# Loop order of the channel-major projection matmuls whose input tiles arrive one by one, and a tidied signature of the token-major helper

A Trainium2 kernel in raw Bass, reviewed for correctness before it was run.

## The reference

~~~python
import math
import jax, jax.numpy as jnp
from jax import lax
import numpy as np
D_MODEL = 1024
BATCH = 1
SEQ = 1024
DEPTH = 1
CHUNK = 64
N_MEM = 256
EPS = 1e-6
DSA_HEADS = 16
DSA_HEAD_DIM = 64
DSA_KV_RANK = 256
IDX_HEADS = 8
IDX_HEAD_DIM = 64
TOPK_MAX = 256
Q_BLOCK = 128
SWA_HEADS = 16
SWA_KV_HEADS = 2
SWA_HEAD_DIM = 64
SWA_WINDOW = 128
SWA_CHUNKS = SWA_WINDOW // CHUNK
SSM_D_INNER = 1024
SSM_HEAD_DIM = 64
SSM_HEADS = SSM_D_INNER // SSM_HEAD_DIM
SSM_GROUPS = 2
SSM_STATE = 128
SSM_CONV = 4
SSM_CONV_DIM = SSM_D_INNER + 2 * SSM_GROUPS * SSM_STATE
XA_HEADS = 4
XA_HEAD_DIM = D_MODEL // XA_HEADS
D_FF = ((-(-8 * D_MODEL // 3) + 255) // 256) * 256
N_BRANCH = 3
IN_SPLITS = (
    DSA_HEADS * DSA_HEAD_DIM,
    DSA_KV_RANK,
    IDX_HEADS * IDX_HEAD_DIM,
    IDX_HEAD_DIM,
    IDX_HEADS,
    SWA_HEADS * SWA_HEAD_DIM,
    SWA_KV_HEADS * SWA_HEAD_DIM,
    SWA_KV_HEADS * SWA_HEAD_DIM,
    SSM_D_INNER,
    SSM_CONV_DIM,
    SSM_HEADS,
    N_BRANCH * D_MODEL,
)
N_IN = sum(IN_SPLITS)
kernel_name = 'hybrid_dsa_swa_ssd_stream_block'
def _rms(x, w):
    xf = x.astype(jnp.float32)
    y = xf * lax.rsqrt(jnp.mean(xf * xf, axis=-1, keepdims=True) + EPS)
    return (y * w.astype(jnp.float32)).astype(x.dtype)
def _layer_norm(x, w, b):
    xf = x.astype(jnp.float32)
    mu = jnp.mean(xf, axis=-1, keepdims=True)
    var = jnp.mean(jnp.square(xf - mu), axis=-1, keepdims=True)
    y = (xf - mu) * lax.rsqrt(var + EPS)
    return (y * w.astype(jnp.float32) + b.astype(jnp.float32)).astype(x.dtype)
def _split_cols(a, sizes):
    out, o = [], 0
    for sz in sizes:
        out.append(a[..., o:o + sz])
        o += sz
    return out
def dsa_mixer(q, c_kv, iq, ik, iw, kv_norm, w_ukv, q_norm, k_norm, ik_w, ik_b):
    b, s = q.shape[:2]
    q = _rms(q.reshape(b, s, DSA_HEADS, DSA_HEAD_DIM), q_norm)
    kv = _rms(c_kv, kv_norm) @ w_ukv
    k = _rms(kv[..., :DSA_HEAD_DIM], k_norm)
    v = kv[..., DSA_HEAD_DIM:]
    iq = iq.reshape(b, s, IDX_HEADS, IDX_HEAD_DIM)
    ik = _layer_norm(ik, ik_w, ik_b)
    iw = iw.astype(jnp.float32) * (IDX_HEADS ** -0.5 * IDX_HEAD_DIM ** -0.5)
    top_k = min(TOPK_MAX, s // 4)
    n_blk = s // Q_BLOCK
    key_chunk = jnp.arange(s) // CHUNK
    def to_blocks(a):
        return jnp.moveaxis(a.reshape((b, n_blk, Q_BLOCK) + a.shape[2:]), 1, 0)
    def block(args):
        qb, iqb, iwb, q_chunk = args
        rel = jax.nn.relu(jnp.einsum('bqhd,bsd->bqhs', iqb, ik).astype(jnp.float32))
        score = jnp.einsum('bqhs,bqh->bqs', rel, iwb)
        admissible = key_chunk[None, :] <= q_chunk[:, None]
        score = jnp.where(admissible[None], score, -jnp.inf)
        _, idx = lax.top_k(score, top_k)
        valid = key_chunk[idx] <= q_chunk[None, :, None]
        kg = jax.vmap(lambda kk, ii: kk[ii])(k, idx)
        vg = jax.vmap(lambda vv, ii: vv[ii])(v, idx)
        logits = jnp.einsum('bqhd,bqkd->bqhk', qb, kg).astype(jnp.float32) * DSA_HEAD_DIM ** -0.5
        logits = jnp.where(valid[:, :, None, :], logits, -jnp.inf)
        p = jax.nn.softmax(logits, axis=-1).astype(vg.dtype)
        return jnp.einsum('bqhk,bqkd->bqhd', p, vg)
    q_chunks = (jnp.arange(s) // CHUNK).reshape(n_blk, Q_BLOCK)
    out = lax.map(block, (to_blocks(q), to_blocks(iq), to_blocks(iw), q_chunks))
    return jnp.moveaxis(out, 0, 1).reshape(b, s, DSA_HEADS * DSA_HEAD_DIM)
def swa_mixer(q, k, v, q_norm, k_norm, sinks):
    b, s = q.shape[:2]
    n_c = s // CHUNK
    grp = SWA_HEADS // SWA_KV_HEADS
    q = _rms(q.reshape(b, n_c, CHUNK, SWA_KV_HEADS, grp, SWA_HEAD_DIM), q_norm)
    k = _rms(k.reshape(b, n_c, CHUNK, SWA_KV_HEADS, SWA_HEAD_DIM), k_norm)
    v = v.reshape(b, n_c, CHUNK, SWA_KV_HEADS, SWA_HEAD_DIM)
    def band(a):
        parts = [jnp.pad(a, ((0, 0), (j, 0), (0, 0), (0, 0), (0, 0)))[:, :n_c]
                 for j in range(SWA_CHUNKS - 1, -1, -1)]
        return jnp.concatenate(parts, axis=2)
    kw, vw = band(k), band(v)
    lag = jnp.repeat(jnp.arange(SWA_CHUNKS - 1, -1, -1), CHUNK)
    valid = jnp.arange(n_c)[:, None] >= lag[None, :]
    logits = jnp.einsum('bclkgd,bcwkd->bckglw', q, kw).astype(jnp.float32) * SWA_HEAD_DIM ** -0.5
    logits = jnp.where(valid[None, :, None, None, None, :], logits, -jnp.inf)
    sink = jnp.broadcast_to(sinks.astype(jnp.float32).reshape(1, 1, SWA_KV_HEADS, grp, 1, 1),
                            logits.shape[:-1] + (1,))
    p = jax.nn.softmax(jnp.concatenate([logits, sink], axis=-1), axis=-1)[..., :-1].astype(vw.dtype)
    out = jnp.einsum('bckglw,bcwkd->bclkgd', p, vw)
    return out.reshape(b, s, SWA_HEADS * SWA_HEAD_DIM)
def _causal_dwconv(u, w, bias):
    c = u.shape[-1]
    y = lax.conv_general_dilated(u, w[:, None, :].astype(u.dtype), window_strides=(1,),
                                 padding=[(SSM_CONV - 1, 0)],
                                 dimension_numbers=('NWC', 'WIO', 'NWC'),
                                 feature_group_count=c)
    return y + bias.astype(u.dtype)
def _ssd(x, a_dt, bm, cm):
    b, s, h, p = x.shape
    n_c = s // CHUNK
    r = h // SSM_GROUPS
    x = x.reshape(b, n_c, CHUNK, SSM_GROUPS, r, p)
    bm = bm.reshape(b, n_c, CHUNK, SSM_GROUPS, SSM_STATE)
    cm = cm.reshape(b, n_c, CHUNK, SSM_GROUPS, SSM_STATE)
    a = a_dt.reshape(b, n_c, CHUNK, SSM_GROUPS, r).transpose(0, 3, 4, 1, 2)
    a_cum = jnp.cumsum(a, axis=-1)
    tril = jnp.tril(jnp.ones((CHUNK, CHUNK), dtype=bool))
    decay_in = jnp.exp(jnp.where(tril, a_cum[..., :, None] - a_cum[..., None, :], -jnp.inf))
    cb = jnp.einsum('bclgn,bcsgn->bgcls', cm, bm)
    y_diag = jnp.einsum('bgrcls,bcsgrp->bclgrp', cb[:, :, None] * decay_in, x)
    def to_clgr(t):
        return t.transpose(0, 3, 4, 1, 2)
    decay_to_end = to_clgr(jnp.exp(a_cum[..., -1:] - a_cum))
    chunk_states = jnp.einsum('bclgn,bclgrp->bcgrpn', bm, x * decay_to_end[..., None])
    chunk_decay = jnp.exp(a_cum[..., -1])
    def step(state, inp):
        st, dec = inp
        return state * dec[..., None, None] + st, state
    init = jnp.zeros(chunk_states.shape[:1] + chunk_states.shape[2:], x.dtype)
    _, prev = lax.scan(step, init, (jnp.moveaxis(chunk_states, 1, 0), jnp.moveaxis(chunk_decay, -1, 0)))
    y_off = jnp.einsum('bclgn,cbgrpn->bclgrp', cm, prev) * to_clgr(jnp.exp(a_cum))[..., None]
    return (y_diag + y_off).reshape(b, s, h, p)
def mamba2_mixer(z, xbc, dt, conv_w, conv_b, dt_bias, a_log, d_skip, norm_w):
    b, s = z.shape[:2]
    f32 = jnp.float32
    xbc = jax.nn.silu(_causal_dwconv(xbc, conv_w, conv_b))
    gn = SSM_GROUPS * SSM_STATE
    xs = xbc[..., :SSM_D_INNER].reshape(b, s, SSM_HEADS, SSM_HEAD_DIM).astype(f32)
    bm = xbc[..., SSM_D_INNER:SSM_D_INNER + gn].reshape(b, s, SSM_GROUPS, SSM_STATE).astype(f32)
    cm = xbc[..., SSM_D_INNER + gn:].reshape(b, s, SSM_GROUPS, SSM_STATE).astype(f32)
    dt = jax.nn.softplus(dt.astype(f32) + dt_bias.astype(f32))
    a = -jnp.exp(a_log.astype(f32))
    y = _ssd(xs * dt[..., None], dt * a, bm, cm) + xs * d_skip.astype(f32)[:, None]
    y = y.reshape(b, s, SSM_D_INNER) * jax.nn.silu(z.astype(f32))
    y = _rms(y.reshape(b, s, SSM_GROUPS, SSM_D_INNER // SSM_GROUPS),
             norm_w.reshape(SSM_GROUPS, SSM_D_INNER // SSM_GROUPS))
    return y.reshape(b, s, SSM_D_INNER).astype(z.dtype)
def memory_cross_attention(u, m, wq, wkv, q_norm, k_norm, wo):
    b, s = u.shape[:2]
    q = _rms((u @ wq).reshape(b, s, XA_HEADS, XA_HEAD_DIM), q_norm)
    kv = (m @ wkv).reshape(b, m.shape[1], 2, XA_HEADS, XA_HEAD_DIM)
    k = _rms(kv[:, :, 0], k_norm)
    v = kv[:, :, 1]
    logits = jnp.einsum('bshd,bmhd->bhsm', q, k).astype(jnp.float32) * XA_HEAD_DIM ** -0.5
    p = jax.nn.softmax(logits, axis=-1).astype(v.dtype)
    o = jnp.einsum('bhsm,bmhd->bshd', p, v).reshape(b, s, XA_HEADS * XA_HEAD_DIM)
    return o @ wo
def swiglu_ffn(u, w_gate_up, w_down):
    gu = u @ w_gate_up
    return (jax.nn.silu(gu[..., :D_FF]) * gu[..., D_FF:]) @ w_down
def setup_inputs(seed: int = 0) -> dict:
    key = jax.random.key(seed)
    ks = iter(jax.random.split(key, 64))
    L = DEPTH
    def nrm(shape, scale):
        return jax.random.normal(next(ks), shape, jnp.float32) * scale
    def gain(shape):
        return 1.0 + nrm(shape, 0.01)
    x = nrm((BATCH, SEQ, D_MODEL), 1.0)
    mem = nrm((BATCH, N_MEM, D_MODEL), 1.0)
    norm_mix = gain((L, D_MODEL))
    w_in = nrm((L, D_MODEL, N_IN), D_MODEL ** -0.5)
    dsa_kv_norm = gain((L, DSA_KV_RANK))
    dsa_w_ukv = nrm((L, DSA_KV_RANK, 2 * DSA_HEAD_DIM), DSA_KV_RANK ** -0.5)
    dsa_q_norm = gain((L, DSA_HEAD_DIM))
    dsa_k_norm = gain((L, DSA_HEAD_DIM))
    idx_k_ln_w = gain((L, IDX_HEAD_DIM))
    idx_k_ln_b = nrm((L, IDX_HEAD_DIM), 0.01)
    swa_q_norm = gain((L, SWA_HEAD_DIM))
    swa_k_norm = gain((L, SWA_HEAD_DIM))
    swa_sinks = nrm((L, SWA_HEADS), 0.5)
    ssm_conv_w = nrm((L, SSM_CONV, SSM_CONV_DIM), SSM_CONV ** -0.5)
    ssm_conv_b = nrm((L, SSM_CONV_DIM), 0.01)
    dt0 = jnp.exp(jax.random.uniform(next(ks), (L, SSM_HEADS), jnp.float32,
                                     minval=math.log(1e-3), maxval=math.log(1e-1)))
    ssm_dt_bias = dt0 + jnp.log(-jnp.expm1(-dt0))
    ssm_a_log = jnp.log(jax.random.uniform(next(ks), (L, SSM_HEADS), jnp.float32, minval=1.0, maxval=16.0))
    ssm_d = gain((L, SSM_HEADS))
    ssm_norm = gain((L, SSM_D_INNER))
    w_br_dsa = nrm((L, DSA_HEADS * DSA_HEAD_DIM, D_MODEL), (DSA_HEADS * DSA_HEAD_DIM) ** -0.5)
    w_br_swa = nrm((L, SWA_HEADS * SWA_HEAD_DIM, D_MODEL), (SWA_HEADS * SWA_HEAD_DIM) ** -0.5)
    w_br_ssm = nrm((L, SSM_D_INNER, D_MODEL), SSM_D_INNER ** -0.5)
    w_out = nrm((L, D_MODEL, D_MODEL), D_MODEL ** -0.5)
    norm_xa = gain((L, D_MODEL))
    norm_mem = gain((L, D_MODEL))
    xa_wq = nrm((L, D_MODEL, XA_HEADS * XA_HEAD_DIM), D_MODEL ** -0.5)
    xa_wkv = nrm((L, D_MODEL, 2 * XA_HEADS * XA_HEAD_DIM), D_MODEL ** -0.5)
    xa_q_norm = gain((L, XA_HEAD_DIM))
    xa_k_norm = gain((L, XA_HEAD_DIM))
    xa_wo = nrm((L, XA_HEADS * XA_HEAD_DIM, D_MODEL), (XA_HEADS * XA_HEAD_DIM) ** -0.5)
    norm_ffn = gain((L, D_MODEL))
    ffn_w_gate_up = nrm((L, D_MODEL, 2 * D_FF), D_MODEL ** -0.5)
    ffn_w_down = nrm((L, D_FF, D_MODEL), D_FF ** -0.5)
    return {
        'x': x, 'mem': mem,
        'norm_mix': norm_mix, 'w_in': w_in,
        'dsa_kv_norm': dsa_kv_norm, 'dsa_w_ukv': dsa_w_ukv, 'dsa_q_norm': dsa_q_norm, 'dsa_k_norm': dsa_k_norm,
        'idx_k_ln_w': idx_k_ln_w, 'idx_k_ln_b': idx_k_ln_b,
        'swa_q_norm': swa_q_norm, 'swa_k_norm': swa_k_norm, 'swa_sinks': swa_sinks,
        'ssm_conv_w': ssm_conv_w, 'ssm_conv_b': ssm_conv_b, 'ssm_dt_bias': ssm_dt_bias,
        'ssm_a_log': ssm_a_log, 'ssm_d': ssm_d, 'ssm_norm': ssm_norm,
        'w_br_dsa': w_br_dsa, 'w_br_swa': w_br_swa, 'w_br_ssm': w_br_ssm, 'w_out': w_out,
        'norm_xa': norm_xa, 'norm_mem': norm_mem, 'xa_wq': xa_wq, 'xa_wkv': xa_wkv,
        'xa_q_norm': xa_q_norm, 'xa_k_norm': xa_k_norm, 'xa_wo': xa_wo,
        'norm_ffn': norm_ffn, 'ffn_w_gate_up': ffn_w_gate_up, 'ffn_w_down': ffn_w_down,
    }
def reference(x, mem, norm_mix, w_in,
              dsa_kv_norm, dsa_w_ukv, dsa_q_norm, dsa_k_norm, idx_k_ln_w, idx_k_ln_b,
              swa_q_norm, swa_k_norm, swa_sinks,
              ssm_conv_w, ssm_conv_b, ssm_dt_bias, ssm_a_log, ssm_d, ssm_norm,
              w_br_dsa, w_br_swa, w_br_ssm, w_out,
              norm_xa, norm_mem, xa_wq, xa_wkv, xa_q_norm, xa_k_norm, xa_wo,
              norm_ffn, ffn_w_gate_up, ffn_w_down):
    b, s, d = x.shape
    for i in range(DEPTH):
        u = _rms(x, norm_mix[i])
        (dq, dckv, iq, ik, iw, sq, sk, sv, zz, xbc, dt, gates) = _split_cols(u @ w_in[i], IN_SPLITS)
        y_dsa = dsa_mixer(dq, dckv, iq, ik, iw, dsa_kv_norm[i], dsa_w_ukv[i], dsa_q_norm[i],
                          dsa_k_norm[i], idx_k_ln_w[i], idx_k_ln_b[i]) @ w_br_dsa[i]
        y_swa = swa_mixer(sq, sk, sv, swa_q_norm[i], swa_k_norm[i], swa_sinks[i]) @ w_br_swa[i]
        y_ssm = mamba2_mixer(zz, xbc, dt, ssm_conv_w[i], ssm_conv_b[i], ssm_dt_bias[i],
                             ssm_a_log[i], ssm_d[i], ssm_norm[i]) @ w_br_ssm[i]
        g = jax.nn.sigmoid(gates.astype(jnp.float32)).astype(x.dtype).reshape(b, s, N_BRANCH, d)
        merged = g[:, :, 0] * y_dsa + g[:, :, 1] * y_swa + g[:, :, 2] * y_ssm
        x = x + merged @ w_out[i]
        x = x + memory_cross_attention(_rms(x, norm_xa[i]), _rms(mem, norm_mem[i]), xa_wq[i], xa_wkv[i],
                                       xa_q_norm[i], xa_k_norm[i], xa_wo[i])
        x = x + swiglu_ffn(_rms(x, norm_ffn[i]), ffn_w_gate_up[i], ffn_w_down[i])
    return x
_drawn_inputs = setup_inputs
def setup_inputs(seed=0):
    import zlib
    import numpy as np
    out = dict(_drawn_inputs(seed))
    spreads = {}
    factors = {'norm_mix': 5.784,
     'dsa_kv_norm': 8.0,
     'dsa_q_norm': 8.0,
     'dsa_k_norm': 8.0,
     'idx_k_ln_w': 8.0,
     'idx_k_ln_b': 8.0,
     'swa_q_norm': 8.0,
     'swa_k_norm': 8.0,
     'swa_sinks': 8.0,
     'ssm_conv_b': 7.488,
     'ssm_d': 8.0,
     'ssm_norm': 8.0,
     'norm_xa': 8.0,
     'norm_mem': 8.0,
     'xa_q_norm': 8.0,
     'xa_k_norm': 8.0,
     'norm_ffn': 8.0}
    for name, (base, spread) in spreads.items():
        noise = np.random.default_rng([zlib.crc32(name.encode()), seed]).standard_normal(out[name].shape)
        drawn = base * np.exp(spread * noise) if base else spread * noise
        out[name] = __import__('jax').numpy.asarray(drawn.astype(out[name].dtype))
    for name, factor in factors.items():
        out[name] = (out[name] * factor).astype(out[name].dtype)
    return out
~~~

## The kernel before

This version passed the check below.

Parts that the change does not touch are left out, as marked.

~~~python
from contextlib import ExitStack
import concourse.bass as bass
from concourse import mybir
F32 = mybir.dt.float32
F32R = mybir.dt.float32r
ALU = mybir.AluOpType
ACT = mybir.ActivationFunctionType
AXX = mybir.AxisListType.X
P = 128
D = 1024
S = 1024
KT = D // P
NT = S // P
CHUNK = 64
EPS = 1e-6
HD = 64
HEADS = 16
PAIRS = HEADS // 2
KV_RANK = 256
IDX_HEADS = 8
TOPK = 256
GROUPS = 2
STATE = 128
XC = (D + 2 * GROUPS * STATE) // P
CONV = 4
N_MEM = 256
MT = N_MEM // P
XH = 4
XD = D // XH
DFF = 2816
FT = DFF // P
FC = 4
FCH = -(-FT // FC)
PARAMS = 9 + 1 + 12 + 4 + 1
NEG = -1e30
TAKEN = -3e38
BARRED = -1e38
AT_SCALE = HD ** -0.5
XA_SCALE = XD ** -0.5
IDX_SCALE = IDX_HEADS ** -0.5 * HD ** -0.5
C_Q, C_CKV, C_IQ, C_IK = 0, 1024, 1280, 1792
C_SQ, C_SK, C_SV, C_Z, C_XBC, C_DT, C_G = 1864, 2888, 3016, 3144, 4168, 5704, 5720
IKW = HD + IDX_HEADS
# ... lines 44 to 61 left out
def build(nc, ap, out):
# ... lines 63 to 70 left out
    with ctx:
        def sem(name):
            return ctx.enter_context(nc.semaphore(name))
        def sb(name, shape, dt=F32, stack=ctx):
            return stack.enter_context(nc.sbuf_tensor(name, shape, dt))
        def dram(name, shape):
            return nc.dram_tensor(name, shape, F32, kind="Internal").ap()
# ... lines 78 to 83 left out
        AH, AL = sb("AH", [P, KT, S], F32R), sb("AL", [P, KT, S], F32R)
        WH, WL = sb("WH", [P, 2, KT, P], F32R), sb("WL", [P, 2, KT, P], F32R)
# ... lines 86 to 97 left out
        MH, ML = sb("MH", [P, KT, N_MEM], F32R, g), sb("ML", [P, KT, N_MEM], F32R, g)
# ... lines 99 to 135 left out
        HH, HL = sb("HH", [P, FC, S], F32R, g2), sb("HL", [P, FC, S], F32R, g2)
        g2.close()
        g.close()
        psG = ctx.enter_context(nc.psum_tensor("psG", [P, 2, S], F32))
        psA = ctx.enter_context(nc.psum_tensor("psA", [P, S], F32))
        psB = ctx.enter_context(nc.psum_tensor("psB", [P, 512], F32))
        psC = ctx.enter_context(nc.psum_tensor("psC", [P, 512], F32))
        s_par, s_const, s_pcol, s_alog = sem("s_par"), sem("s_const"), sem("s_pcol"), sem("s_alog")
        x_in = [sem("x_in0"), sem("x_in1")]
        x_tr, x_cp = sem("x_tr"), sem("x_cp")
        n_sq, n_acc, n_sum, n_rstd, n_out, n_hi, n_lo = (sem(f"n_{x}") for x in ("sq", "acc", "sum", "rstd", "out", "hi", "lo"))
        w_in = [sem(f"w_in{i}") for i in range(4)]
        w_hi, w_lo = sem("w_hi"), sem("w_lo")
# ... lines 149 to 169 left out
        c_s, c_mx0, c_mx, c_exp, c_t, c_cp, c_pv, c_ri, c_o, c_ot, c_hi, c_lo = (
            sem(f"c_{x}") for x in ("s", "mx0", "mx", "exp", "t", "cp", "pv", "ri", "o", "ot", "hi", "lo"))
        f_hi, f_lo = sem("f_hi"), sem("f_lo")
        o_tr, o_cp, o_st = sem("o_tr"), [sem("o_cp0"), sem("o_cp1")], [sem("o_st0"), sem("o_st1")]
# ... lines 174 to 177 left out
        MIX, XA, FFN, MEM, CW, CB, KVN, SSN, XQN, XKN, DQ, DK, SQ, SK, IW, IB = (
# ... lines 179 to 191 left out
        def long(kind, t):
            return kind == "dsa" and (t + 1) * P > 512
        def turns_of(kind, q, h, t, nb):
            pairs, short = NT * PAIRS, 512 // P * PAIRS
# ... lines 196 to 213 left out
        norms = [(memT, MEM, N_MEM, msq, mrst, mtmp, MH, ML)] + [
            (src, gain, S, sqb, rst, tmp, AH, AL) for src, gain in ((xT0, MIX), (xT, XA), (xT, FFN))]
        @block.sync
        def _(sp):
            def turn(i):
                src, tiles, _ = turns[i]
                for t in range(tiles):
                    q = turn_first[i] + t
                    if q >= 2:
                        sp.wait_ge(x_tr, q - 1)
                    sp.dma_start(tmp[:, q % 2, :], src[t]).then_inc(x_in[q % 2], 16)
            def weight_tiles(name, lo, hi):
                _, w, k0, kn, c0, width, count = next(x for x in plan if x[0] == name)
                t0 = first[name]
                def one(u, j):
# ... lines 229 to 233 left out
                    else:
                        c = c0 + P * u + 4 * P * j
                    sp.dma_start(wraw[:, slot, 0:kn, 0:width], w_dram[w][:, k0:k0 + kn, bass.ds(c, width)])\
                        .then_inc(w_in[slot], 16)
                if hi is not None:
                    for u in range(lo, hi):
                        one(u, 0)
                elif count % 4 == 0 and count > 4:
                    for u in range(4):
                        one(u, 0)
# ... lines 244 to 286 left out
                    for i in range(2):
                        sp.wait_ge(g_st[i], 16 * 16)
                else:
                    sp.wait_ge(s_zt, c)
                sp.dma_start(zt[:, :, :], z_d[:, :, c * P:(c + 1) * P].rearrange("k p s -> p k s"))\
                    .then_inc(s_zin, 16)
            weight_tiles("br0", 0, 4)
            for i in range(2):
                sp.wait_ge(y_st[i], 16 * 64)
            sp.wait_ge(s_yst, 16 * NT)
            def mixer_in(b, k):
                if b:
                    sp.wait_ge(b_lo, KT * (b - 1) + k + 1)
                sp.dma_start(mixed(k), y_d[b, k]).then_inc(b_in[k], 16)
            for k in range(KT):
                mixer_in(0, k)
            for b in range(3):
                for k in range(KT):
                    n = KT * b + k
                    if n >= 2:
                        read_out(sp, first[f"br{b}"] + k - 2)
                    sp.dma_start(sqb[:, n % 2, :], gate_d[n]).then_inc(g_in[n % 2], 16)
                    if k < 4:
                        weight_tiles(f"br{b}", k + 4, k + 5)
                    elif b < 2:
                        weight_tiles(f"br{b + 1}", k - 4, k - 3)
                    if b < 2:
                        mixer_in(b + 1, k)
                if b == 0:
                    sp.dma_start(xT[:, :, :], x_d.rearrange("k p s -> p k s")).then_inc(x_back, 16)
            weight_tiles("out", 0, 4)
            sp.wait_ge(b_lo, 3 * KT)
            sp.dma_start(xkT[:, :, :], xk_d).then_inc(xkv_back, 16)
            sp.dma_start(xv[:, :, :], xv_d).then_inc(xkv_back, 16)
            weight_tiles("out", 4, 8)
            weights("xq")
            weights("xo")
            for c in range(0, FT, FC):
                weights(f"gu{c}")
                weights(f"dn{c}")
            for t in range(NT):
                sp.wait_ge(o_cp[t % 2], t // 2 + 1)
                sp.dma_start(out_rows[t], sqb[:, t % 2, :]).then_inc(o_st[t % 2], 16)
            for i in range(2):
                sp.wait_ge(o_st[i], 16 * NT // 2)
        @block.gpsimd
        def _(pool):
            pool.memset(prow[:, :], 0.0).then_inc(s_const, 1)
            pool.memset(ident[:, :], 0.0).then_inc(s_const, 1)
            pool.memset(ones[:, :], 1.0).then_inc(s_const, 1)
            pool.memset(bones[:, :], 0.0).then_inc(s_const, 1)
            pool.memset(cmask[:, :], 0.0).then_inc(s_const, 1)
            pool.wait_ge(s_const, 5)
            pool.affine_select(out=ident[:, :], in_=ident[:, :], compare_op=ALU.not_equal, fill=1.0, base=0,
                               pattern=[[-1, P]], channel_multiplier=1).then_inc(s_const, 1)
            pool.affine_select(out=tri[:, :], in_=ones[:, :], compare_op=ALU.is_ge, fill=0.0, base=0,
                               pattern=[[1, P]], channel_multiplier=-1).then_inc(s_const, 1)
            pool.affine_select(out=cmask[:, :], in_=cmask[:, :], compare_op=ALU.is_ge, fill=NEG, base=0,
                               pattern=[[1, P]], channel_multiplier=-1).then_inc(s_const, 1)
            for i in range(2):
                pool.wait_ge(s_const, 8 + i)
                pool.memset(bones[i * HD:(i + 1) * HD, i * HD:(i + 1) * HD], 1.0).then_inc(s_const, 1)
            def split(name):
                _, w, k0, kn, c0, width, count = next(x for x in plan if x[0] == name)
                t0 = first[name]
                def one(u, j):
                    raw, two = (t0 + u) % 4, (t0 + u) % 2
                    src = wraw[:, raw, 0:kn, 0:width]
                    hi, lo = WH[:, two, 0:kn, 0:width], WL[:, two, 0:kn, 0:width]
                    if t0 + u >= 2:
                        pool.wait_ge(mm, t0 + u - 1 + 4 * j)
                    pool.wait_ge(w_in[raw], 16 * ((t0 + u) // 4 + 1 + j))
                    pool.sem_inc(pool_go, 1)
                    pool.tensor_copy(hi, src).then_inc(w_hi, 1)
                    pool.wait_ge(w_hi, t0 + u + 1 + 4 * j)
                    pool.tensor_tensor(lo, src, hi.bitcast(F32), ALU.subtract).then_inc(w_lo, 1)
                if count % 4 == 0 and count > 4:
                    for u in range(4):
                        one(u, 0)
                    with pool.Fori(0, count // 4 - 1) as j:
                        for u in range(4, 8):
                            one(u, j)
                else:
                    for u in range(count):
                        one(u, 0)
            def stage(n, src, staged):
                pool.tensor_copy(qst[:, n % 2, :, :], src.unsqueeze(1).to_broadcast([P, 2, P])).then_inc(staged, 1)
                for h in range(2):
                    a, b = slice(h * HD, (h + 1) * HD), slice((1 - h) * HD, (2 - h) * HD)
                    pool.wait_ge(staged, 3 * n + 1 + h)
                    pool.tensor_tensor(qst[b, n % 2, h, :], src[a], qst[a, n % 2, h, :].bitcast(F32), ALU.subtract)\
                        .then_inc(staged, 1)
                pool.wait_ge(staged, 3 * n + 3)
            def stage_indexer():
                for m in range((NT - TOPK // P) * IDX_HEADS // 2):
                    if m == 0:
                        all_read_out(pool, first["gate"])
                    if m >= 2:
                        pool.wait_ge(ix_pe, 2 * m - 2)
                    t, p = TOPK // P + m // (IDX_HEADS // 2), m % (IDX_HEADS // 2)
                    stage(m, iqT[:, p, t * P:(t + 1) * P], ix_q)
            def stage_queries(q0):
                for q in range(q0, q0 + NT * PAIRS):
                    if q == q0:
                        pool.wait_ge(q_done, KT * (q0 // 64 + 1))
                    if q >= 2:
                        pool.wait_ge(a_s, 2 * q - 2)
                    t, p = (q - q0) // PAIRS, q % PAIRS
                    stage(q, qT[:, p, t * P:(t + 1) * P], a_q)
            pool.wait_ge(s_const, 10)
            for name in ("xk", "xv", "ikw", "ckv", "iq"):
                split(name)
            stage_indexer()
            for name in ("gate", "z", "q", "sk", "sv"):
                split(name)
            stage_queries(0)
            split("sq")
            stage_queries(64)
            for name in ("dt", "xbc"):
                split(name)
            def add_mask(n):
                pool.wait_ge(s_df, n + 1)
                pool.tensor_tensor(tmp[:, n % 2, 512:1024].rearrange("p (h l) -> p h l", h=4),
                                   tmp[:, n % 2, 0:512].rearrange("p (h l) -> p h l", h=4),
                                   cmask[:, :].unsqueeze(1).to_broadcast([P, 4, P]), ALU.add).then_inc(s_dm, 1)
            def gate(c):
                pool.wait_ge(s_ysum, c + 1)
                pool.wait_ge(s_ztok, c + 1)
                pool.tensor_tensor(yt[:, :], yt[:, :], ztok[:, :], ALU.mult).then_inc(s_yg, 1)
            for c in range(NT):
                add_mask(4 * c)
                add_mask(4 * c + 1)
                if c:
                    gate(c - 1)
                add_mask(4 * c + 2)
                add_mask(4 * c + 3)
                pool.wait_ge(s_xw, c + 1)
                pool.tensor_tensor(heads3(xtok[:, c % 2, :], HEADS), heads3(xtok[:, c % 2, :], HEADS),
                                   wide(dskip[:, :], [P, HEADS, HD]), ALU.mult).then_inc(s_skip, 1)
            gate(NT - 1)
            for name in ("br0", "br1", "br2", "out", "xq", "xo"):
                split(name)
            for c in range(0, FT, FC):
                split(f"gu{c}")
                split(f"dn{c}")
        @block.tensor
        def _(pe):
            def turn(i):
                _, tiles, _ = turns[i]
                for t in range(tiles):
                    q = turn_first[i] + t
                    pe.wait_ge(x_in[q % 2], 16 * (q // 2 + 1))
                    if q:
                        pe.wait_ge(x_cp, q)
                    for k in range(KT):
                        last = nc.tensor.transpose(psA[:, k * P:(k + 1) * P], tmp[:, q % 2, k * P:(k + 1) * P], ident[:, :])
                    last.then_inc(x_tr, 1)
            def halves(n):
                return [(h, min(h + 512, n)) for h in range(0, n, 512)]
            def norm(i):
                n, acc = norms[i][2], norms[i][4]
                pe.wait_ge(n_acc, (KT - 1) * (i + 1))
                for a, b in halves(n):
                    last = nc.tensor.matmul(psA[:, a:b], ones[:, :], acc[:, a:b], start=True, stop=True)
                last.then_inc(n_sum, 1)
            def channel_tile(i, j, hi=AH, lo=AL, kn=KT, n=S, ready=None):
                w = i % 2
                pe.wait_ge(w_lo, i + 1 + 2 * j)
                if i >= 2:
                    pe.wait_ge(free[w], i // 2 + j)
                for a, b in halves(n):
                    for k in range(kn):
                        if ready is not None and a == 0:
                            pe.wait_ge(ready[0], ready[1] + k + 1)
                        for x, (l, r) in enumerate(((WH, hi), (WH, lo), (WL, hi))):
                            last = nc.tensor.matmul(psG[:, w, a:b], l[:, w, k, :], r[:, k, a:b],
                                                    start=(k == 0 and x == 0), stop=(k == kn - 1 and x == 2))
                last.then_inc(mm, 1)
            def token_tiles(i, width, tiles=NT, hi=AH, lo=AL):
                w = i % 2
                pe.wait_ge(w_lo, i + 1)
                if i >= 2:
                    pe.wait_ge(free[w], i // 2)
                for t in range(tiles):
                    for k in range(KT):
                        for x, (l, r) in enumerate(((hi, WH), (lo, WH), (hi, WL))):
                            last = nc.tensor.matmul(psG[:, w, t * P:t * P + width], l[:, k, t * P:(t + 1) * P], r[:, w, k, 0:width],
                                                    start=(k == 0 and x == 0), stop=(k == KT - 1 and x == 2))
                last.then_inc(mm, 1)
            def token_turn(i, raw):
                pe.wait_ge(t_raw, i + 1)
                if i:
                    pe.wait_ge(t_out, i)
                for t in range(NT):
                    last = nc.tensor.transpose(psA[:, t * P:(t + 1) * P], raw[:, t * P:(t + 1) * P], ident[:, :])
                last.then_inc(t_tr, 1)
            def gemm(name, ready=None, **kw):
                count = next(x for x in plan if x[0] == name)[-1]
                t0 = first[name]
                channel_tile(t0, 0, ready=ready, **kw)
                channel_tile(t0 + 1, 0, **kw)
                if count > 2:
                    with pe.Fori(0, count // 2 - 1) as j:
                        for u in (2, 3):
                            channel_tile(t0 + u, j, **kw)
            def key_prep(i):
                pe.wait_ge(kp_step, 10 * i + 6)
                for t in range(NT):
                    last = nc.tensor.transpose(psA[:, t * P:(t + 1) * P], rst[:, t * P:(t + 1) * P], ident[:, :])
                last.then_inc(kp_step, 1)
            def normed(name, i0, n, over, sq, ssum, ln, tiles_each, squares=sqb, ready=None, **kw):
                t0 = first[name]
                def sums(u, j):
                    pe.wait_ge(sq, i0 + u + 1 + 2 * j)
                    if u % tiles_each == 0 and i0 + u >= tiles_each:
                        pe.wait_ge(ln, (i0 + u) // tiles_each + j * (2 // tiles_each))
                    for a, b in halves(n):
                        last = nc.tensor.matmul(psA[:, a:b], over[:, :], squares[:, u % 2, a:b], start=(u % tiles_each == 0),
                                                stop=(u % tiles_each == tiles_each - 1))
                    last.then_inc(ssum, 1)
                def step(u, j):
                    channel_tile(t0 + u, j, n=n, **kw)
                    sums(u - 1, j)
                channel_tile(t0, 0, n=n, ready=ready, **kw)
                step(1, 0)
                step(2, 0)
                with pe.Fori(0, KT // 2 - 2) as j:
                    step(3, j)
                    step(4, j)
                channel_tile(t0 + KT - 1, 0, n=n, **kw)
                sums(KT - 2, 0)
                sums(KT - 1, 0)
            def keys(q, kind, t):
                return (0, t + 1) if kind == "dsa" else (max(0, t - 1), min(t + 1, 2))
            def products(dst, slot, h, hi, lo):
                r = slice(h * HD, (h + 1) * HD)
                for a, b in halves(hi.shape[1]):
                    nc.tensor.matmul(dst[:, a:b], qst[:, slot, h, :], hi[:, a:b], start=True, stop=False)
                    last = nc.tensor.matmul(dst[:, a:b], qst[r, slot, h, :], lo[r, a:b], start=False, stop=True)
                return last
            def att_scores(q, h, pp, kind, t, p, first_static):
                k0, nb = keys(q, kind, t)
                pe.wait_ge(a_q, 3 * (q + 1) + 3 * pp)
                if first_static >= 2:
                    pe.wait_ge(a_mx0, 2 * q + h - 1 + 2 * pp)
                i = 0 if kind == "dsa" else 1 + p // (PAIRS // 2)
                products(psG[:, h, 0:nb * P], q % 2, h, kh[:, i, k0 * P:(k0 + nb) * P], kl[:, i, k0 * P:(k0 + nb) * P]).then_inc(a_s, 1)
            def att_turn(q, h, pp, kind, t):
                pe.wait_ge(a_exp, 2 * q + h + 1 + 2 * pp)
                for bank, b0, b1, n in turns_of(kind, q, h, t, keys(q, kind, t)[1]):
                    if n:
                        pe.wait_ge(a_cp[bank], n + (2 if long(kind, t) else 1) * pp)
                    for b in range(b0, b1):
                        last = nc.tensor.transpose(psA[:, bank * 512 + (b - b0) * P:bank * 512 + (b - b0 + 1) * P],
                                                   tmp[:, h, b * P:(b + 1) * P], ident[:, :])
                    last.then_inc(a_t[bank], 1)
            def att_values(q, h, pp, kind, t, p):
                k0, nb = keys(q, kind, t)
                if 2 * q + h >= 4:
                    pe.wait_ge(a_oc, q - 1 + pp)
                o = (psB, psC)[q % 2][:, h * HD:(h + 1) * HD]
                for bank, b0, b1, n in turns_of(kind, q, h, t, nb):
                    pe.wait_ge(a_cp[bank], n + 1 + (2 if long(kind, t) else 1) * pp)
                    for b in range(b0, b1):
                        if kind == "dsa":
                            v = kvt[:, b, HD:2 * HD]
                        else:
                            v = svt[:, k0 + b, (p // 4) * HD:(p // 4 + 1) * HD]
                        last = nc.tensor.matmul(o, sqb[:, h, b * P:(b + 1) * P], v, start=(b == 0), stop=(b == nb - 1))
                last.then_inc(a_pv, 1)
            def att_out(q, pp):
                pe.wait_ge(a_o, q + 1 + pp)
                nc.tensor.transpose((psB, psC)[q % 2][:, P:2 * P], otok[:, q % 2, :], ident[:, :]).then_inc(a_ot, 1)
            def attention(kind, q0):
                def pair(q, pp, t, p, before, after):
                    att_scores(q, 1, pp, kind, t, p, 2 * q + 1)
                    att_turn(q, 0, pp, kind, t)
                    if before is not None:
                        att_values(q - 1, 1, pp, kind, *before)
                    if after is not None:
                        att_scores(q + 1, 0, pp, kind, *after, 2 * q + 2)
                    att_values(q, 0, pp, kind, t, p)
                    att_turn(q, 1, pp, kind, t)
                    if before is not None:
                        att_out(q - 1, pp)
                att_scores(q0, 0, 0, kind, 0, 0, 2 * q0)
                for t in range(NT):
                    q = q0 + PAIRS * t
                    pair(q, 0, t, 0, (t - 1, PAIRS - 1) if t else None, (t, 1))
                    if kind == "dsa" and t:
                        with pe.Fori(0, PAIRS // 2 - 1) as j:
                            for u in (1, 2):
                                pair(q + u, 2 * j, t, u, (t, u - 1), (t, u + 1))
                    else:
                        for p in range(1, PAIRS - 1):
                            pair(q + p, 0, t, p, (t, p - 1), (t, p + 1))
                    pair(q + PAIRS - 1, 0, t, PAIRS - 1, (t, PAIRS - 2), (t + 1, 0) if t < NT - 1 else None)
                q = q0 + NT * PAIRS - 1
                att_values(q, 1, 0, kind, NT - 1, PAIRS - 1)
                att_out(q, 0)
            pe.wait_ge(s_const, 10)
            pe.wait_ge(s_par, 16 * PARAMS)
            nc.tensor.transpose(psB[:, 0:P], prow[:, :], ident[:, :]).then_inc(s_pcol, 1)
            turn(0)
            pe.wait_ge(x_cp, MT)
            norm(0)
            pe.wait_ge(n_rstd, 1)
            turn(1)
            pe.wait_ge(x_cp, MT + NT)
            normed("xk", 0, N_MEM, ones, xk_sq, xk_sum, xk_ln, 2, squares=msq, ready=(n_lo, 0), hi=MH, lo=ML)
            pe.wait_ge(xk_ln, XH)
            norm(1)
            for i in range(KT):
                token_tiles(first["xv"] + i, P, MT, MH, ML)
            channel_tile(first["ikw"], 0, ready=(n_lo, KT))
            gemm("ckv")
            token_turn(0, tmp[:, 1, :])
            all_read_out(pe, first["iq"])
            for t in range(NT):
                for k in range(2):
                    nc.tensor.matmul(psB[:, t:t + 1], sqb[:, k, t * P:(t + 1) * P], ones[:, 0:1], start=(k == 0), stop=(k == 1))
            pe.wait_ge(t_out, 1)
            for t in range(NT):
                for k in range(2):
                    last = nc.tensor.matmul(psA[:, t * P:(t + 1) * P], ckvT[:, k, t * P:(t + 1) * P], wukv[:, k, :],
                                            start=(k == 0), stop=(k == 1))
            last.then_inc(kv_pe, 1)
            channel_tile(first["iq"], 0)
            channel_tile(first["iq"] + 1, 0)
            pe.wait_ge(ik_step, 10)
            pe.wait_ge(kv_done, 1)
            for t in range(NT):
                last = nc.tensor.transpose(psA[:, t * P:(t + 1) * P], ikd[:, t * P:(t + 1) * P], ident[:, :])
            last.then_inc(ik_step, 1)
            channel_tile(first["iq"] + 2, 0)
            key_prep(0)
            channel_tile(first["iq"] + 3, 0)
            pe.wait_ge(ik_step, 14)
            all_read_out(pe, first["gate"])
            for v, (t, h) in enumerate(ix_units):
                if v >= 2:
                    pe.wait_ge(ix_relu, v - 1)
                pe.wait_ge(ix_q, 3 * (v // 2 + 1))
                n = (t + 1) * P
                products(psG[:, v % 2, 0:n], v // 2 % 2, h % 2, ikh[:, 0:n], ikl[:, 0:n]).then_inc(ix_pe, 1)
            pe.wait_ge(ix_relu, len(ix_units))
            gemm("gate")
            gemm("z")
            normed("q", 0, S, bones, q_sq, q_sum, q_ln, 1)
# ... lines 636 to 738 left out
            for b in range(3):
                gemm(f"br{b}", ready=(b_lo, KT * b))
            gemm("out", ready=(b_lo, 3 * KT))
            norm(2)
            normed("xq", KT, S, ones, xk_sq, xk_sum, xk_ln, 2, ready=(n_lo, 2 * KT))
            units = NT * XH
            pe.wait_ge(xk_done, 4 * XH)
# ... lines 746 to 788 left out
            for c in range(0, FT, FC):
                gemm(f"gu{c}", ready=None if c else (n_lo, 3 * KT))
                gemm(f"dn{c}", ready=(f_lo, c), hi=HH, lo=HL, kn=min(FC, FT - c))
            all_read_out(pe, n_tiles)
            for t in range(NT):
# ... lines 794 to 799 left out
        def _(act):
# ... lines 801 to 818 left out
            def norm_round(i, k):
                n, scaled, hi = norms[i][2], norms[i][5], norms[i][6]
                act.wait_ge(n_out, KT * i + k + 1)
                act.activation(hi[:, k, 0:n], scaled[:, k % 2, 0:n], ACT.Copy).then_inc(n_hi, 1)
            def norm(i):
                norm_squares(i)
# ... lines 825 to 878 left out
            def token_raw(i, name, raw):
# ... lines 880 to 882 left out
                act.sem_inc(free[first[name] % 2], 1)
            def token_out(i, dst, width):
                act.wait_ge(t_tr, i + 1)
                act.activation(dst, heads3(psA[:, :])[:, :, 0:width], ACT.Copy).then_inc(t_out, 1)
            nc.scalar.preload_act_table_set("natural_log_exp_and_others")
            act.wait_ge(s_par, 16 * PARAMS)
# ... lines 889 to 927 left out
            iq_out(3)
            for v, (t, h) in enumerate(ix_units):
                n = (t + 1) * P
                act.wait_ge(ix_pe, v + 1)
# ... lines 932 to 949 left out
            def att_exp(q, h, pp, n, swa):
                act.wait_ge(a_mx, 2 * q + h + 1 + 2 * pp)
                act.activation(tmp[:, h, 0:n], tmp[:, h, 0:n], ACT.Exp, bias=stat[:, h, 0:1], scale=AT_SCALE,
                               accum_out=stat[:, q % 2, 4 + h:5 + h]).then_inc(a_exp, 1)
                if swa is not None:
                    act.activation(stat[:, q % 2, 6 + h:7 + h], nsink[:, swa + h:swa + h + 1], ACT.Exp,
                                   bias=stat[:, h, 0:1], scale=-1.0).then_inc(a_snk, 1)
# ... lines 957 to 972 left out
            def attention(kind, q0, b):
                def sink(p):
                    return 2 * p if kind == "swa" else None
                def pair(q, pp, t, p, before, after):
                    att_copy(q, 0, pp, kind, t)
                    att_exp(q, 1, pp, nk(kind, t), sink(p))
                    if after is not None:
                        att_exp(q + 1, 0, pp, nk(kind, after[0]), sink(after[1]))
                    att_copy(q, 1, pp, kind, t)
                    if before is not None:
                        att_store(q - 1, pp, b, *before)
                att_exp(q0, 0, 0, nk(kind, 0), sink(0))
                for t in range(NT):
                    q = q0 + PAIRS * t
                    pair(q, 0, t, 0, (t - 1, PAIRS - 1) if t else None, (t, 1))
                    if kind == "dsa" and t:
                        with act.Fori(0, PAIRS // 2 - 1) as j:
                            for u in (1, 2):
# ... lines 991 to 1070 left out
            for b in range(4):
                act.wait_ge(mm, first[("br0", "br1", "br2", "out")[b]])
                for k in range(KT):
# ... lines 1074 to 1078 left out
                    src = mixed(k) if b < 3 else merged[:, k, :]
                    act.activation(AH[:, k, :], src, ACT.Copy).then_inc(b_hi, 1)
            norm(2)
            head_norms("xq", KT, S, xk_sq, xk_sum, xk_ln, xk_rstd, xk_done, 2, 1.0 / XD)
            units = NT * XH
            for w in range(units + 3):
# ... lines 1085 to 1097 left out
                if w >= 3:
                    t, h, z = (w - 3) // XH, (w - 3) % XH, (w - 3) % 2
                    act.wait_ge(c_ot, w - 2)
                    act.activation(AH[:, 2 * h:2 * h + 2, t * P:(t + 1) * P], heads3(psG[:, z, 512:768], 2), ACT.Copy)\
                        .then_inc(c_hi, 1)
            norm(3)
# ... lines 1104 to 1119 left out
        def _(dve):
            def turn(i):
                _, tiles, dst = turns[i]
                for t in range(tiles):
                    q = turn_first[i] + t
                    dve.wait_ge(x_tr, q + 1)
# ... lines 1126 to 1132 left out
            def norm(i):
                src, gain, n, _, acc, scaled, hi, lo = norms[i]
                dve.wait_ge(n_rstd, 2 * i + 2)
                def scale(k):
# ... lines 1137 to 1141 left out
                for k in range(KT):
                    if k < KT - 1:
                        scale(k + 1)
                    dve.wait_ge(n_hi, KT * i + k + 1)
                    dve.tensor_tensor(lo[:, k, 0:n], scaled[:, k % 2, 0:n], hi[:, k, 0:n].bitcast(F32), ALU.subtract).then_inc(n_lo, 1)
            def head_norms(name, i0, n, dst, gain, sq, rstd, done, each, root_of=rst):
                t0 = first[name]
                def at(u, j):
                    return dst[:, bass.ds(u + 2 * j, 1), :].rearrange("p a s -> p (a s)") if not isinstance(j, int) else dst[:, u, :]
                def gained(u, j):
                    dve.wait_ge(sq, i0 + u + 1 + 2 * j)
# ... lines 1153 to 1232 left out
            key_gain(0, DK)
            for v, (t, h) in enumerate(ix_units):
                n = (t + 1) * P
                sc = scores[:, sc_off[t]:sc_off[t] + n]
# ... lines 1237 to 1276 left out
            def att_max(q, h, pp, kind, t, p):
# ... lines 1278 to 1282 left out
                if q % (NT * PAIRS):
                    before = t if p else t - 1
                    bank, _, _, m = turns_of(kind, q - 1, h, before, nk(kind, before) // P)[-1]
                    dve.wait_ge(a_t[bank], m + 1 + (2 if long(kind, before) else 1) * pp)
                if swa is not None and u >= 130:
                    dve.wait_ge(a_snk, u - 129)
                dve.sem_inc(dve_go, 1)
                dve.tensor_tensor_reduce(out=tmp[:, h, 0:n], in0=psG[:, h, 0:n], in1=mask, scale=1.0, scalar=TAKEN,
                                         op0=ALU.add, op1=ALU.max, accum_out=stat[:, h, 1:2]).then_inc(a_mx0, 1)
                dve.wait_ge(a_mx0, u + 1 + 2 * pp)
                if swa is None:
                    dve.tensor_scalar(stat[:, h, 0:1], stat[:, h, 1:2], -AT_SCALE, None, ALU.mult).then_inc(a_mx, 1)
                else:
# ... lines 1296 to 1318 left out
            def attention(kind, q0):
                def pair(q, pp, t, p, before, after):
                    att_max(q, 1, pp, kind, t, p)
                    att_copy(q, 0, pp, kind, t)
                    if before is not None:
                        att_div(q - 1, pp, kind == "swa")
                    if after is not None:
                        att_max(q + 1, 0, pp, kind, *after)
                    att_copy(q, 1, pp, kind, t)
                att_max(q0, 0, 0, kind, 0, 0)
                for t in range(NT):
                    q = q0 + PAIRS * t
                    pair(q, 0, t, 0, (t - 1, PAIRS - 1) if t else None, (t, 1))
                    if kind == "dsa" and t:
                        with dve.Fori(0, PAIRS // 2 - 1) as j:
                            for u in (1, 2):
# ... lines 1335 to 1356 left out
            def convolve(j):
                for u in range(2):
# ... lines 1359 to 1361 left out
                    dve.wait_ge(mm, i + 1 + 2 * j)
                    if not isinstance(j, int):
                        dve.wait_ge(cv_out, u - 1 + 2 * j)
                    dve.tensor_scalar(acc, ps, pcol[:, bass.ds(CW + (CONV - 1) * XC + k, 1)], pcol[:, bass.ds(CB + k, 1)],
# ... lines 1366 to 1453 left out
            def split_mixer(b):
                for k in range(KT):
                    n = KT * b + k
                    dve.wait_ge(b_hi, n + 1)
                    src = mixed(k) if b < 3 else merged[:, k, :]
                    dve.tensor_tensor(AL[:, k, :], src, AH[:, k, :].bitcast(F32), ALU.subtract).then_inc(b_lo, 1)
            for b in range(3):
                split_mixer(b)
# ... lines 1462 to 1476 left out
            def residual(name):
                norm_after = {"out": 2, "xo": 3}.get(name)
                for k in range(KT):
                    i = first[name] + k
                    dve.wait_ge(mm, i + 1)
                    dve.tensor_tensor(xT[:, k, :], psG[:, i % 2, :], xT[:, k, :], ALU.add).then_inc(free[i % 2], 1)
                    if norm_after and k >= 2:
                        add_squares(norm_after, k - 1)
                if norm_after:
# ... lines 1486 to 1491 left out
            for w in range(units + 3):
# ... lines 1493 to 1512 left out
                if w >= 3:
                    t, h, z = (w - 3) // XH, (w - 3) % XH, (w - 3) % 2
                    a = (slice(None), slice(2 * h, 2 * h + 2), slice(t * P, (t + 1) * P))
                    dve.wait_ge(c_hi, w - 2)
                    dve.tensor_tensor(AL[a], heads3(psG[:, z, 512:768], 2), AH[a].bitcast(F32), ALU.subtract).then_inc(c_lo, 1)
            residual("xo")
            norm(3)
# ... lines 1520 to 1536 left out
NAMES = ["x", "mem", "norm_mix", "w_in", "dsa_kv_norm", "dsa_w_ukv", "dsa_q_norm", "dsa_k_norm", "idx_k_ln_w", "idx_k_ln_b",
# ... lines 1538 to 1540 left out
def kernel(**inputs):
# ... lines 1542 to 1546 left out
    for name in NAMES:
        a = np.ascontiguousarray(inputs[name])
        arrays[f"in_{name}"] = a
        ap[name] = nc.dram_tensor(f"in_{name}", a.shape, mybir.dt.from_np(a.dtype), kind="ExternalInput").ap()
    out = nc.dram_tensor("out_x", (1, S, D), F32, kind="ExternalOutput").ap()
# ... lines 1552 to 1555 left out
~~~

## The change

When `channel_tile` is given a `ready` semaphore, its input is still being split into hi and lo halves one k tile at a time. The new order runs both 512-column halves of a k tile as soon as that tile is ready, so TensorE has twice the work between waits while ScalarE and VectorE prepare the next tile. Calls without `ready` keep the old order, half by half. `token_tiles` loses its default arguments, because its call names them all.

~~~diff
--- before.py
+++ after.py
@@ -453,17 +453,20 @@
                 w = i % 2
                 pe.wait_ge(w_lo, i + 1 + 2 * j)
                 if i >= 2:
                     pe.wait_ge(free[w], i // 2 + j)
-                for a, b in halves(n):
-                    for k in range(kn):
-                        if ready is not None and a == 0:
-                            pe.wait_ge(ready[0], ready[1] + k + 1)
-                        for x, (l, r) in enumerate(((WH, hi), (WH, lo), (WL, hi))):
-                            last = nc.tensor.matmul(psG[:, w, a:b], l[:, w, k, :], r[:, k, a:b],
-                                                    start=(k == 0 and x == 0), stop=(k == kn - 1 and x == 2))
+                if ready is None:
+                    order = [(k, a, b) for a, b in halves(n) for k in range(kn)]
+                else:
+                    order = [(k, a, b) for k in range(kn) for a, b in halves(n)]
+                for k, a, b in order:
+                    if ready is not None and a == 0:
+                        pe.wait_ge(ready[0], ready[1] + k + 1)
+                    for x, (l, r) in enumerate(((WH, hi), (WH, lo), (WL, hi))):
+                        last = nc.tensor.matmul(psG[:, w, a:b], l[:, w, k, :], r[:, k, a:b],
+                                                start=(k == 0 and x == 0), stop=(k == kn - 1 and x == 2))
                 last.then_inc(mm, 1)
-            def token_tiles(i, width, tiles=NT, hi=AH, lo=AL):
+            def token_tiles(i, width, tiles, hi, lo):
                 w = i % 2
                 pe.wait_ge(w_lo, i + 1)
                 if i >= 2:
                     pe.wait_ge(free[w], i // 2)
~~~

## The check

The check is the build for the chip, then a run in the instruction-level simulator with its race detector on. The run must end, and the outputs must be finite and agree with the reference within bounds. The ways it can end:

A. it passes
B. a data race: two accesses to the same memory (SBUF, PSUM or DRAM) that nothing orders, a PSUM bank conflict among them
C. a semaphore race: a wait that different increments can meet, or an increment or clear that is not ordered with a wait and can change what the wait sees
D. deadlock or hang: instructions wait on each other for ever, whether the build finds the cycle, the simulator stops, or the run times out
E. NaN or inf turns up in an output or on the way
F. wrong values: finite, but they differ from the reference by more than the check allows
G. a read of memory that was never written or still holds another tile's data, or an access out of bounds
H. the build refuses the kernel: no space, an operand or instruction that the hardware rules do not allow, or a check of the builder such as low-precision accumulation
I. the chip stops the program with an error

## The review, before the run

**Accumulation groups in PSUM.** This is the first risk, because two groups are now open together. `psG` is `[P, 2, S]` in fp32, so each `w` slot is 4 KiB, and `halves(1024)` gives 0:512 and 512:1024, one 2 KiB bank each. With psA, psB and psC the total is 16 KiB, so every tensor starts on a bank boundary. The Trainium skill's PSUM page says a starting matmul clears written-bits only in its own bank and the quadrants it writes. The second half's `start` at `k == 0` therefore cannot disturb the first half. `start` and `stop` depend on k and x alone, so each half still gets one start, all its additions and one stop. `normed` already leaves two halves of `psA` open across other matmuls for `xq`, so the build and simulator accept the pattern.

**Waits and increments.** `if ready is not None and a == 0` fires once per k, before that k's first half, since `halves` lists a = 0 first. The waits are `ready[1] + 1` to `ready[1] + kn` in the old sequence, and `last.then_inc(mm, 1)` still comes once, on the last matmul. No increment sits between the waits, so no new cycle can form. `last` is now (kn-1, second half, x=2), and PE completes matmuls in program order.

**Operands of the second half.** It used to run after all kn waits and now runs after k+1. For `n_lo`, the increment follows a subtract over `lo[:, k, 0:n]`, the whole row, which itself waits for `n_hi`. For `b_lo`, it follows `AL[:, k, :]`, again the whole row, after `b_hi`. For `f_lo` the writer is not shown. The base `c` and step of one mean one increment per FF tile, which fits a full-S write. An increment placed after only half a row would now race.

**The second bank's earlier readers.** `pe.wait_ge(free[w], i // 2 + j)` covers every earlier projection tile in that slot. That settles `ikw`, `br1`, `br2`, `out`, `xq`, `gu0` and each `dn`. `br0` follows the state-space phase, which may use `psG` without `free`. There the second bank is first written after `b_lo >= 1` instead of 8. That increment comes from VectorE after its earlier work and after ScalarE's `b_hi`. The load it consumes was issued only after `sp.wait_ge(s_yst, 16 * NT)`. No PSUM reader lies between the first and eighth split in `split_mixer`, so the earlier wait is as strong as the later one.

**Input tiles used again.** Writers of AH wait on whole `mm` counts, such as `act.wait_ge(mm, first[...])`. PE does not signal inside a tile, so nothing can overwrite a k tile early because of the new order.

**Other callers.** `xk` has n = 256, hence one half and the old order. The `Fori` bodies never pass `ready`. For `dn`, kn is 4, and 2 for the last group (22 - 20); the stop uses kn. `xo` has to follow cross attention, whose `c_lo` counts units of one token block and one head, not k tiles. A `ready` built on that would break under the new order, but no shown call does this.

**Signature.** The shown call is `token_tiles(first["xv"] + i, P, MT, MH, ML)`, which gives every argument. `ikw` goes through `token_turn`. A hidden call relying on the defaults would stop the build.

**Numerics and shapes.** Each output element sees the same 3·kn products in the same order. Slices and dtypes are unchanged.

Least trust: the unseen code, namely the `f_lo` writer and any further caller of `token_tiles`.

Chances: A 95%, B 2%, C 0.3%, D 0.5%, E 0.2%, F 0.7%, G 0.3%, H 0.9%, I 0.1%.

Forecast: A

## The result

The version passed the check.

## Why

The version passed. Apart from the signature, the change alters only the order of a tile's matmuls, and with it when PE reads and writes each half. Five places are worth checking.

**Two accumulation groups open at once.** In the new order, `for k in range(kn) for a, b in halves(n)` starts columns 0:512 and 512:1024 before either has stopped. Each half is 512 fp32 values, which is 2 KiB. `psG` takes 8 KiB, `psA` 4 KiB, `psB` and `psC` 2 KiB each, so together they fill the 16 KiB and each half is exactly one bank. The Trainium skill's PSUM page states that a starting matmul clears written-bits only in its own bank. The second half's start therefore leaves the first half's partial sum alone.

The version before already had such a pair. `sums` for `xq` starts both halves of `psA` on an even `u` and stops them on the next tile, with `channel_tile` matmuls in between, and that version passed.

A split at 256 columns would have put two groups in one bank. On a chip the second start would have cleared the first group's bits, and the first group's `k == 1` matmul would then have overwritten its `k == 0` products, giving finite wrong values (not run).

**Start and stop flags.** `start=(k == 0 and x == 0)` does not depend on a, so each half gets its own start. Had start been tied to the first entry of `order`, the second half would have had none. On a chip it would have added to whatever its bank held wherever the bits were set (not run).

**Operands read earlier.** The second half of tile k now runs after wait k+1 instead of after all kn waits. The wait is guarded by `a == 0`, and `halves` yields a = 0 first, so it precedes both halves of that k. One increment covers a whole row:
- For `n_lo`, the subtract writes `lo[:, k, 0:n]`, after `n_hi`.
- For `b_lo`, the subtract writes `AL[:, k, :]`, after `b_hi`.

Had the increment followed only columns 0:512, the second half of the same k could have run before its data (not run). For `f_lo` the bases count out: the last group has c = 20 and kn = 2, so it waits for 21 and 22. The line that raises `f_lo` is left out above. The clean race-detector run speaks for it, but the ordering line cannot be quoted.

**Bank written earlier.** `pe.wait_ge(free[w], i // 2 + j)` still stands before the first matmul into the slot, so earlier projection tiles have been drained. For `br0` the second bank is now first written after `b_lo` reaches 1 rather than 8. That increment comes from VectorE, after ScalarE's `b_hi`, and the loop in `split_mixer` reads no PSUM between its first and last split. Whether the preceding state-space phase uses `psG` is left out. The pass shows only that whatever it does is ordered.

**Counts and signature.** `mm` still rises once per tile, on the last matmul, and the wait values and their sequence are unchanged. The `Fori` bodies in `gemm` and `normed` never pass `ready`, so they keep the old order. The build accepted the shorter `token_tiles` signature, so no call that the build traced relied on a default.

Each output element receives the same products in the same order, so the numerics do not move. Nothing above shows whether the new order is faster.

## On a chip

The skill's PSUM page reports the rule this rests on, that a start clears one bank and only that bank, as measured on trn2, so the two open groups should behave the same there. No chip run is shown, so the real overlap between PE and the engines that fill the k tiles, and any gain in time, stay open.

## The review in hindsight

The review was right, and the deciding step was the bank count: each `psG` slot is 4 KiB and each half one 2 KiB bank, so "the second half's `start` at `k == 0` therefore cannot disturb the first half". It backed this with `normed`, which already held two halves of `psA` open in the passing version; that is stronger than a rule alone.

It also asked what the second half had been getting for free from the old order, namely all kn waits. It then checked that each `n_lo` and `b_lo` increment covers a full row, and argued from VectorE's loop that `b_lo >= 1` is as good as 8 for the bank's earlier readers. ScalarE's `b_hi` loop is partly left out, so for that engine only the pass speaks.

It marked the `f_lo` writer and any further `token_tiles` caller as unseen and kept some chance for them. Both turned out harmless. No real flaw stands out.

## What to carry to other kernels

When a loop swap interleaves accumulation groups, count bytes to see that each group has its own PSUM bank, and check that every group keeps its own start and stop. Then list which waits the later part used to inherit from the old order, and check that each single increment covers all the data the moved matmul now reads. Do the same for the output: find what frees each bank before its new, earlier first write.
